# A change to a kernel

A Trainium2 kernel in raw Bass. Each change is traced through the code before it is run; then its result is given, and at the end why.

## The inputs

From the reference program:

~~~python
D_MODEL = 1024
BATCH = 1
SEQ = 256
DEPTH = 2
GRID_W = 64
CTX_LEN = 256
N_MIXERS = 2
NORM_EPS = 1e-6
N_MOD = 6
SSD_D_INNER = 2 * D_MODEL
SSD_HEAD_DIM = 64
SSD_N_HEADS = SSD_D_INNER // SSD_HEAD_DIM
SSD_N_GROUPS = 4
SSD_D_STATE = 128
SSD_CONV = 5
SSD_CHUNK = 128
SSD_CONV_DIM = SSD_D_INNER + 2 * SSD_N_GROUPS * SSD_D_STATE
SSD_IN_DIM = SSD_D_INNER + SSD_CONV_DIM + 2 * SSD_N_HEADS
ATT_HEAD_DIM = 64
ATT_Q_HEADS = D_MODEL // ATT_HEAD_DIM
ATT_KV_HEADS = 4
ATT_GROUP = ATT_Q_HEADS // ATT_KV_HEADS
ATT_Q_BLOCK = 128
ATT_SCALE = ATT_HEAD_DIM ** -0.5
ROPE_THETA = 10000.0
ATT_QKV_DIM = (ATT_Q_HEADS + 2 * ATT_KV_HEADS) * ATT_HEAD_DIM
MOE_GROUPS = 4
MOE_EXPERTS_PER_GROUP = 8
MOE_EXPERTS = MOE_GROUPS * MOE_EXPERTS_PER_GROUP
MOE_TOP_K = 2
MOE_D_FF = D_MODEL // 2
MOE_ROW_BLOCK = 256
N_SSD_LAYERS = (DEPTH + 1) // 2
N_ATT_LAYERS = DEPTH // 2
kernel_name = "hybrid_ssd_gqa_hmoe_dit"
~~~

The reference program's inputs, by name, type and shape:

~~~text
x: float32 [1, 256, 1024]
c: float32 [1, 1024]
ctx: float32 [1, 256, 1024]
c_ctx: float32 [1024]
mod_w: float32 [2, 1024, 6144]
mod_b: float32 [2, 6144]
norm1_g: float32 [2, 1024]
norm2_g: float32 [2, 1024]
ssd_w_in: float32 [1, 1024, 5184]
ssd_conv_w: float32 [1, 5, 3072]
ssd_conv_b: float32 [1, 3072]
ssd_dt_bias: float32 [1, 2, 32]
ssd_a_log: float32 [1, 2, 32]
ssd_d: float32 [1, 32]
ssd_norm_g: float32 [1, 2048]
ssd_w_out: float32 [1, 2048, 1024]
att_w_qkv: float32 [1, 1024, 1536]
att_q_gain: float32 [1, 64]
att_k_gain: float32 [1, 64]
att_w_o: float32 [1, 1024, 1024]
moe_w_group: float32 [2, 1024, 4]
moe_b_group: float32 [2, 4]
moe_w_router: float32 [2, 1024, 32]
moe_b_router: float32 [2, 32]
moe_w_gate: float32 [2, 32, 1024, 512]
moe_w_up: float32 [2, 32, 1024, 512]
moe_w_down: float32 [2, 32, 512, 1024]
~~~

## The kernel

This version passes the check below. Parts that the changes do not touch are left out, as marked.

~~~python
from contextlib import ExitStack
import numpy as np
import concourse.bass as bass
from concourse import mybir
ALU = mybir.AluOpType
ACT = mybir.ActivationFunctionType
AX = mybir.AxisListType.X
F32 = mybir.dt.float32
I32 = mybir.dt.int32
U32 = mybir.dt.uint32
P = 128
D = 1024
KD = D // P
SEQ = 256
NT = 2 * SEQ // P
# ... lines 16 to 19 left out
COLS = 512
MODU = NMOD * D // COLS
MODC = 4 * COLS
MODG = NMOD * D // MODC
DI = 2048
HEADS, HD, GROUPS, NS = 32, 64, 4, 128
HG = HEADS // GROUPS
TAPS = 5
XBC = DI + 2 * GROUPS * NS
NCH = XBC // P
GW = DI // GROUPS
QH, KVH = 16, 4
E, EG, EPG, F = 32, 4, 8, 512
BR = 64
C_ID, C_LE, C_GT, C_GE, C_LT, C_ONE, C_IOTA = (i * P for i in range(7))
# ... lines 35 to 41 left out
C_N = C_PICK + 8
SKIP = 8192
def overflow_blocks(tokens):
    return (2 * tokens - 1) // BR
def consts_array():
# ... lines 47 to 50 left out
    for half, w, r in np.ndindex(2, 2, 2):
        pick[32 * (2 * w + half) + r, half, w, r] = 1
    e = np.broadcast_to(np.arange(E)[None], (P, E))
    half, row = np.divmod(np.arange(P)[:, None], BR)
    to = 2 * (np.arange(E)[None] * BR + row) + half - SKIP
    return np.concatenate([*parts, tok, e, e * BR, np.zeros((P, P)), row, to, pick.reshape(P, 8)], 1).astype(np.float32)
def rope_array():
    half = HD // 2
# ... lines 59 to 64 left out
def hybrid_block(nc, a, out):
    ctx = ExitStack()
    with ctx:
        def sem(name):
            return ctx.enter_context(nc.semaphore(name))
        def sb(name, shape, dt=F32):
            return ctx.enter_context(nc.sbuf_tensor(name, shape, dt))
        def dram(name, shape):
            return nc.dram_tensor(name, shape, F32, kind="Internal").ap()
        RING3 = 3 * SLOT
        mem = sb("mem", [P, RING3 + 38912])
        def region(at, size, pattern=None, parts=P, **dims):
            v = mem[0:parts, at:at + size]
            return v.rearrange(pattern, **dims) if pattern else v
        A0 = RING3
        A_XROW, A_AT, A_BCT, A_Y, A_H, A_WORK = A0, A0 + 8192, A0 + 12288, A0 + 18432, A0 + 26624, A0 + 30720
        ring_at = [0, SLOT, 2 * SLOT, A0, A0 + SLOT, A0 + 2 * SLOT]
        consts = sb("consts", [P, C_N])
        smalls = sb("smalls", [P, 512])
        sm_at = [0]
        def small(size, pattern=None, **dims):
            v = smalls[:, sm_at[0]:sm_at[0] + size]
            sm_at[0] += size
            assert sm_at[0] <= 512
            return v.rearrange(pattern, **dims) if pattern else v
        ident = consts[:, C_ID:C_ID + P]
# ... lines 91 to 96 stand in the diff
        for u in range(XBC // COLS):
            mine, other = (0, 2) if u % 2 == 0 else (2, 0)
# ... lines 99 to 101 left out
        U_EARLY = {unit: n for n, unit in enumerate(early)}
        U_Z = len(early)
        U_WOUT = U_Z + 4
# ... lines 105 to 111 left out
        order6 = [order3[(first6 - U_Z + j) % 3] for j in range(3)] + [3, 4, 5]
        def slot_of(n):
            if n < U_Z:
                return early_slots[n]
            return order3[(n - U_Z) % 3] if n < first6 else order6[(n - first6) % 6]
# ... lines 117 to 126 left out
        z_mm = sem("z_mm")
# ... lines 128 to 155 left out
        def unit(n, pattern="p (k n) -> p k n", **dims):
            dims = dims or {"k": KD}
            at = ring_at[slot_of(n)]
            return mem[:, at:at + SLOT].rearrange(pattern, **dims)
        def unit_wait(eng, n):
            eng.wait_ge(ring_in[slot_of(n)], 16 * use_of[n])
# ... lines 162 to 200 left out
        mhalf = small(4)
# ... lines 202 to 207 left out
        def bc(v, axis, n):
            v = v.unsqueeze(axis)
            return v.to_broadcast([n if i == axis else m for i, m in enumerate(v.shape)])
        def link(dve, ins):
            chain[0] += 1
            ins.then_inc(dve_chain, 1)
            dve.wait_ge(dve_chain, chain[0])
        mrow = region(A_Y, 1024, "p (b n) -> p b n", b=2)
        mbias = region(A_Y + 1024, 1024, "p (b n) -> p b n", b=2)
        NG = 2 * MODG
        mod_zero = sem("mod_zero")
        mod_ev = sem("mod_ev")
# ... lines 220 to 273 left out
        xin = region(A_H, NT * D, "p (t d) -> p t d", t=NT)
        xn = [region(at, 4096, "p (t d) -> p t d", t=NT) for at in (A_Y + 4096, A_WORK)]
        aT = [region(at, 4096, "p (k n) -> p k n", k=KD) for at in (A_AT, A_BCT + 6144)]
# ... lines 277 to 353 left out
        def norm1_pe(pe, l):
            if l:
                pe.wait_ge(moe_out, 1)
            for i in range(8):
                s, kp = divmod(i, 4)
# ... lines 359 to 364 left out
                for kk in range(2):
                    for t in range(2):
                        c = kk * SEQ + t * P
                        tp = nc.tensor.transpose(psum[N1B[i % 6]][:, c:c + P], xn[l][:, 2 * s + t, 2 * kp + kk::KD],
                                                 ident)
                tp.then_inc(n1_tp, 1)
        def mod_cols_pe(pe):
            pe.wait_ge(mod_ev, 1)
            for k in range(KD):
                for half in range(2):
                    mm = nc.tensor.matmul(psum[6][64 * half:64 * half + 64, 4 * k:4 * k + 4], lhsT=mrow[:, 0, k::KD],
# ... lines 376 to 382 stand in the diff
        PADW = SEQ + TAPS - 1
        cin = region(A_WORK, 4 * PADW, "p (b s n) -> p b s n", b=2, s=2)
        cacc = region(A_WORK + 1040, 1024, "p (b n) -> p b n", b=2)
        cxT = region(A_WORK + 2064, 1024, "p (b n) -> p b n", b=2)
        convw = region(A_WORK + 3088, NCH * TAPS, "p (c j) -> p c j", c=NCH)
        convb = region(A_WORK + 3208, NCH)
        wdt = region(A_Y + 3072, KD * 64, "p (k n) -> p k n", k=KD)
        sw_in = sem("sw_in")
        cv_pad = sem("cv_pad")
        cv_in = sem("cv_in")
        cv_out = sem("cv_out")
        cv_silu = sem("cv_silu")
        cv_tp = sem("cv_tp")
        cv_row = sem("cv_row")
        DECAYS_AT = 3
        NROW = 20
        def conv_pe(pe):
            def transposes(c):
                pe.wait_ge(cv_silu, c + 1)
                if c >= 2:
                    pe.wait_ge(cv_row, c - 1)
                for t in range(NT):
                    src = cxT[:, c % 2, t * P:(t + 1) * P] if c < 16 else BT[:, c - 16, t * P:(t + 1) * P]
                    tp = nc.tensor.transpose(psum[4 + c % 2][:, t * P:(t + 1) * P], src, ident)
# ... lines 407 to 410 left out
            for c in range(NCH):
                if c == DECAYS_AT:
                    decay_pe(pe)
                if c % 4 == 0:
                    unit_wait(pe, U_EARLY["xbc", c // 4])
                w = unit(U_EARLY["xbc", c // 4])
                if c >= 2:
                    pe.wait_ge(cv_in, c - 1)
                for k in range(KD):
                    mm = nc.tensor.matmul(psum[c % 2][:, :], lhsT=w[:, k, (c % 4) * P:(c % 4 + 1) * P],
                                          rhs=aT[0][:, k, :], start=(k == 0), stop=(k == KD - 1))
                mm.then_inc(cv_mm, 1)
                if 2 <= c < NROW + 2:
                    transposes(c - 2)
                mod_pe(pe, mod_after(c))
        def conv_act(act):
            act.wait_ge(cv_pad, 2)
# ... lines 428 to 433 stand in the diff
                        act.wait_ge(cv_out, c - 1)
                    nc.scalar.activation(cin[:, c % 2, :, 2:2 + SEQ], psum[c % 2][:, :].rearrange(
                        "p (s n) -> p s n", s=2), ACT.Copy).then_inc(cv_in, 1)
                if 1 <= c < NCH + 1:
                    d = c - 1
                    act.wait_ge(cv_out, d + 1)
                    if 2 <= d < 16:
                        act.wait_ge(cv_tp, d - 1)
                    to = cxT[:, d % 2, :] if d < 16 else BT[:, d - 16, :] if d < 20 else CT[:, d - 20, :]
                    nc.scalar.activation(to, cacc[:, d % 2, :], ACT.Silu, bias=convb[:, d:d + 1]).then_inc(cv_silu, 1)
# ... lines 444 to 450 stand in the diff
            for b in range(2):
                nc.vector.memset(cin[:, b, :, :], 0.0).then_inc(cv_pad, 1)
            dve.wait_ge(sw_in, 16 * 5)
            for c in range(NCH):
                if c == DECAYS_AT:
                    decay_dve(dve)
                dve.wait_ge(cv_in, c + 1)
                if c >= 2:
                    dve.wait_ge(cv_silu, c - 1)
# ... lines 460 to 465 left out
                        link(dve, st)
                st.then_inc(cv_out, 1)
# ... lines 468 to 474 stand in the diff
        dtb = region(A_WORK + 5632, 64)
        alog = region(A_WORK + 5696, 64)
        nega = region(A_WORK + 5760, 64)
        dt_mm = sem("dt_mm")
        dt_x = sem("dt_x")
        dt_u = sem("dt_u")
        dt_w = sem("dt_w")
        dt_l = sem("dt_l")
# ... lines 483 to 488 stand in the diff
            for t in range(NT):
                for k in range(KD):
                    mm = nc.tensor.matmul(psum[7][:, t * 64:(t + 1) * 64], lhsT=aT[0][:, k, t * P:(t + 1) * P],
                                          rhs=wdt[:, k, :], start=(k == 0), stop=(k == KD - 1))
            mm.then_inc(dt_mm, 1)
        def dt_dve(dve):
            x, r, w, m, u, lg = tmp6
            dve.wait_ge(dt_mm, 1)
            link(dve, nc.vector.tensor_tensor(x.rearrange("p (t n) -> p t n", t=NT),
                                              psum[7][:, 0:256].rearrange("p (t n) -> p t n", t=NT),
                                              bc(dtb, 1, NT), ALU.add))
# ... lines 500 to 510 left out
            link(dve, nc.vector.tensor_tensor(w, w, u, ALU.mult))
# ... lines 512 to 521 stand in the diff
            x, r, w, m, u, lg = tmp6
            act.wait_ge(sw_in, 16 * 5)
            nc.scalar.activation(nega, alog, ACT.Exp).then_inc(dt_u, 1)
            act.wait_ge(dt_x, 1)
            nc.scalar.activation(u, w, ACT.Exp, scale=-1.0).then_inc(dt_u, 1)
            act.wait_ge(dt_w, 1)
            nc.scalar.activation(lg, w, ACT.Ln).then_inc(dt_l, 1)
        def decay_act(act):
            for d in range(2):
                act.wait_ge(ex_mm, d + 1)
                nc.scalar.activation(EX[:, d].rearrange("p t w h -> p (t w h)"), psum[7][:, 0:384],
                                     ACT.Exp).then_inc(ex_ev, 1)
        def decay_pe(pe):
# ... lines 535 to 562 stand in the diff
        sc_mix = sem("sc_mix")
        sc_y = sem("sc_y")
# ... lines 565 to 700 stand in the diff
        gn_ms = sem("gn_ms")
        gn_rs = sem("gn_rs")
        gn_y = sem("gn_y")
# ... lines 704 to 828 stand in the diff
        mA = region(M0 + 2048, 2048, "p (s d) -> p s d", s=2)
# ... lines 830 to 835 left out
        NR = EG + E
# ... lines 837 to 910 left out
        def norm2_pool(pool, l):
# ... lines 912 to 918 stand in the diff
            mod_wait(pool, NG if l else MODG)
            for s in range(ns):
                pool.dma_start(mA[:, s, :], mod_dram[l, s:s + 1, 4 * D:5 * D].to_broadcast([P, D])).then_inc(n2_in, 16)
                pool.dma_start(mB[:, s, :], mod_dram[l, s:s + 1, 3 * D:4 * D].to_broadcast([P, D])).then_inc(n2_in, 16)
            pool.dma_start(gain2, a["norm2_g"][l:l + 1, :].to_broadcast([P, D])).then_inc(n2_in, 16)
            pool.dma_start(wrt[:, :, 0:EG], a["moe_w_group"][l].rearrange("(p k) n -> p k n", k=KD)).then_inc(n2_in, 16)
            pool.dma_start(wrt[:, :, EG:], a["moe_w_router"][l].rearrange("(p k) n -> p k n", k=KD)).then_inc(n2_in, 16)
            pool.dma_start(brt[:, 0:EG], a["moe_b_group"][l:l + 1, :].to_broadcast([P, EG])).then_inc(n2_in, 16)
            pool.dma_start(brt[:, EG:], a["moe_b_router"][l:l + 1, :].to_broadcast([P, E])).then_inc(n2_in, 16)
            pool.wait_ge(n2_ms, l + 1)
            nc.gpsimd.tensor_tensor(rstd[:, :], ms[:, :], mhalf[:, :], ALU.pow).then_inc(n2_rstd, 1)
            for s in range(ns):
                pool.dma_start(gate2[:, s, :], mod_dram[l, s:s + 1, 5 * D:6 * D].to_broadcast([P, D])).then_inc(n2_g2, 16)
        N2_IN = [16 * 9, 16 * 16]
        def norm2_act(act, l):
            nt, t0 = tiles[l], base_t[l]
            for t in range(nt):
                mixer_done(act, l, t)
                if t == 0 and l == 0:
                    act.wait_ge(gn_tp, 16)
# ... lines 939 to 952 left out
        def norm2_pe(pe, l):
# ... lines 954 to 958 left out
            def logits(t):
# ... lines 960 to 962 left out
                for k in range(KD):
                    mm = nc.tensor.matmul(psum[6][:, t * NR:(t + 1) * NR], lhsT=fT[:, t % 2, k, :], rhs=wrt[:, k, :],
                                          start=(k == 0), stop=(k == KD - 1))
                mm.then_inc(rt_lg, 1)
            for t in range(nt):
                pe.wait_ge(n2_f, t0 + t + 1)
                for half in range(2):
                    if t >= 1:
                        pe.wait_ge((n2_ea, n2_ed)[half], t0 + t)
                    for k in range(4):
                        tp = nc.tensor.transpose(psum[4 + half][:, k * P:(k + 1) * P], frow[:, t % 2, 4 * half + k::KD],
# ... lines 974 to 1113 left out
        HF = F // 2
# ... lines 1115 to 1503 left out
            def turn(i):
                pe.wait_ge(at_p, i + 1)
                if i >= 2:
                    pe.wait_ge(at_pe, i - 1)
                for k in range(NT):
                    tp = nc.tensor.transpose(psum[2 + i % 2][:, k * P:(k + 1) * P], prob[:, i % 2, k * P:(k + 1) * P], ident)
                tp.then_inc(at_pt, 1)
# ... lines 1511 to 1573 left out
        def attn_dve(dve):
# ... lines 1575 to 1614 left out
            def evac(i):
                dve.wait_ge(at_pt, i + 1)
                if i >= 2:
                    dve.wait_ge(at_pv, i - 1)
                V.tensor_copy(probT[:, i % 2].rearrange("p k n -> p (k n)"), psum[2 + i % 2][:, :]).then_inc(at_pe, 1)
# ... lines 1620 to 1637 left out
            for i in range(2 * NTL):
                u, t = divmod(i, NTL)
                cs = slice(u * COLS, (u + 1) * COLS)
# ... lines 1641 to 1666 left out
        def _(sp):
# ... lines 1668 to 1670 left out
            for n in range(U_MOE[0]):
                load_unit(sp, n)
                if n == U_Z + 2:
# ... lines 1674 to 1680 left out
            for t in range(NTL):
                sp.wait_ge(cb_x, NT + t + 1)
                sp.dma_start(out[0, t * P:(t + 1) * P, :], xin[:, t, :]).then_inc(out_st, 16)
            sp.wait_ge(out_st, 16 * NTL)
        @block.gpsimd
        def _(pool):
            pool.dma_start(xin[:, 0:2, :], a["x"][0].rearrange("(t p) d -> p t d", p=P)).then_inc(x_in, 16)
            pool.dma_start(xin[:, 2:4, :], a["ctx"][0].rearrange("(t p) d -> p t d", p=P)).then_inc(x_in, 16)
            pool.dma_start(wdt, a["ssd_w_in"][0, :, DI + XBC:].rearrange("(p k) n -> p k n", k=KD)).then_inc(sw_in, 16)
            pool.dma_start(convw, a["conv_w"]).then_inc(sw_in, 16)
# ... lines 1691 to 1696 stand in the diff
            norm1_pool(pool, 0)
# ... lines 1698 to 1704 stand in the diff
            norm1_rstd_pool(pool, 1)
            attn_pool(pool)
# ... lines 1707 to 1709 left out
        def _(act):
            act.wait_ge(s_c, 32)
            for r in range(2):
                nc.scalar.activation(silu_c[:, :, r], craw[:, r, :], ACT.Silu).then_inc(s_silu_c, 1)
            norm1_square_act(act, 0)
            norm1_act(act, 0)
# ... lines 1716 to 1722 stand in the diff
            norm1_act(act, 1)
            attn_act(act)
# ... lines 1725 to 1727 left out
        def _(pe):
# ... lines 1729 to 1732 left out
            scan_pe(pe)
# ... lines 1734 to 1760 left out
~~~

## The check

Each version is built for the chip and then run in the instruction-level simulator with its race detector on. The run must end, and the outputs must be finite and agree with the reference within bounds. A version can fail by a data race, a semaphore race, a deadlock, NaN or inf, wrong values, a read of memory that it has not written, or a refusal by the build. The simulator fills memory that was never written with NaN and refuses most reads of bytes that still belong to an earlier tile. The race detector takes semaphore waits and drains, with what follows from them, as order. Queue order serves between TensorE's matmuls and transposes, except in the row-tile case below; on another engine it does not order a compute instruction's write after an earlier compute instruction's read, whatever the distance. It also counts as data races, when nothing orders them, two engines on one PSUM bank and 32-partition quadrant, reads included; two matmuls from different row tiles of one tiling mode into one bank and quadrant; and two Pool instructions in which different Q7 cores both read or both write the same 16 partitions, the cores being counted from each operand's start partition. A wait on an engine's compute instruction covers its earlier compute instructions. Most reads of SBUF or PSUM bytes last written under another tensor's name are refused, padding included.

## Change 1, to the kernel above

~~~diff
--- before.py
+++ after.py
@@ -91,6 +91,7 @@
         psum = [ctx.enter_context(nc.psum_tensor(f"bank{i}", [P, COLS], F32)) for i in range(8)]
         mod_dram = dram("mod_dram", [2, 2, NMOD * D])
         f_dram = dram("f_dram", [NT * P, D])
+        ac_dram = dram("ac_dram", [2, NT, GROUPS, HG * P])
         MOD_FIRST = 4
         early = [("mod", q) for q in range(MOD_FIRST)]
         early_slots = [1, 2, 0, 1]
@@ -376,7 +377,7 @@
                                           rhs=consts[:, C_PICK + 4 * half:C_PICK + 4 * half + 4], start=True, stop=True,
                                           skip_group_check=True)
             mm.then_inc(n1_mc, 1)
-        xrow = region(A_XROW, 8192, "p (t c) -> p t c", t=NT)
+        xrow = region(A_XROW, 8192, "p (g t c) -> p g t c", g=GROUPS, t=NT)
         BT = region(A_BCT, 2048, "p (g n) -> p g n", g=GROUPS)
         CT = region(A_BCT + 2048, 2048, "p (g n) -> p g n", g=GROUPS)
         Brow = region(A_BCT + 4096, 2048, "p (t g n) -> p t g n", t=NT, g=GROUPS)
@@ -428,6 +429,11 @@
             for c in range(NCH + 3):
                 if c == DECAYS_AT:
                     decay_act(act)
+                if c == DECAYS_AT + 1:
+                    for d in range(2):
+                        act.wait_ge(ex_ac, d + 1)
+                        act.dma_start(ac_dram[d].rearrange("t g (r n) -> (t g r) n", r=HG), acT[:, d, :]).then_inc(
+                            ac_st, 16)
                 if c < NCH:
                     act.wait_ge(cv_mm, c + 1)
                     if c >= 2:
@@ -444,7 +450,7 @@
                 if 3 <= c < NROW + 3:
                     d = c - 3
                     act.wait_ge(cv_tp, d + 1)
-                    to = xrow[:, :, d * P:(d + 1) * P] if d < 16 else Brow[:, :, d - 16, :]
+                    to = xrow[:, d // 4, :, d % 4 * P:(d % 4 + 1) * P] if d < 16 else Brow[:, :, d - 16, :]
                     nc.scalar.activation(to, psum[4 + d % 2][:, :].rearrange("p (t n) -> p t n", t=NT),
                                          ACT.Copy).then_inc(cv_row, 1)
         def conv_dve(dve):
@@ -468,7 +474,9 @@
                 mod_dve(dve, mod_after(c))
         dtT = A_WORK + 6144
         dt = region(dtT, 256, "p (t d h) -> p t d h", t=NT, d=2)
-        dtA = region(dtT + 256, 256, "p (t d h) -> p t d h", t=NT, d=2)
+        dtA = region(dtT + 256, 256, "p (d t h) -> p d t h", t=NT, d=2)
+        negac = region(A_Y + 7168, 256, "p (d t h) -> p d t h", t=NT, d=2)
+        acT = region(A_Y + 7424, 256, "p (d n) -> p d n", d=2)
         EX = region(dtT + 512, 768, "p (d t w h) -> p d t w h", d=2, t=NT, w=3)
         wend = region(dtT + 1280, 256, "p (d t h) -> p d t h", d=2, t=NT)
         tmp6 = [region(A_WORK + 4096 + 256 * i, 256) for i in range(6)]
@@ -483,6 +491,8 @@
         dt_A = sem("dt_A")
         ex_mm = sem("ex_mm")
         ex_ev = sem("ex_ev")
+        ex_ac = sem("ex_ac")
+        ac_st = sem("ac_st")
         wend_ok = sem("wend_ok")
         def dt_pe(pe):
             pe.wait_ge(sw_in, 16 * 5)
@@ -512,10 +522,14 @@
             dtf = dt.rearrange("p t d h -> p (t d h)")
             link(dve, nc.vector.tensor_tensor(dtf, w, r, ALU.add))
             link(dve, nc.vector.tensor_scalar(nega, nega, -1.0, None, ALU.mult))
-            nc.vector.tensor_tensor(dtA.rearrange("p t d h -> p t (d h)"), dt.rearrange("p t d h -> p t (d h)"),
-                                    bc(nega, 1, NT), ALU.mult).then_inc(dt_A, 1)
+            nc.vector.tensor_tensor(dtA.rearrange("p d t h -> p t d h"), dt,
+                                    bc(nega.rearrange("p (d h) -> p d h", d=2), 1, NT), ALU.mult).then_inc(dt_A, 1)
         def decay_dve(dve):
-            dve.wait_ge(ex_ev, 2)
+            for d in range(2):
+                dve.wait_ge(ex_ev, d + 1)
+                rows = psum[7][:, 0:384].rearrange("p (t w h) -> p t w h", t=NT, w=3)
+                nc.vector.tensor_scalar(negac[:, d], rows[:, :, 0, :], -1.0, None, ALU.mult)
+                nc.vector.tensor_copy(acT[:, d, :], psum[7][:, 384:512]).then_inc(ex_ac, 1)
             for d in range(2):
                 nc.vector.tensor_tensor(wend[:, d], EX[:, d, :, 1, :], dt[:, :, d, :], ALU.mult).then_inc(wend_ok, 1)
         def dt_act(act):
@@ -535,28 +549,45 @@
             pe.wait_ge(dt_A, 1)
             for d in range(2):
                 if d:
-                    pe.wait_ge(ex_ev, 1)
+                    pe.wait_ge(ex_ac, 1)
                 upto, after = ((C_LE, C_GT), (C_GE, C_LT))[d]
                 for t in range(NT):
                     for w, c in enumerate((upto, after, C_ONE)):
                         at = (t * 3 + w) * HEADS
                         mm = nc.tensor.matmul(psum[7][:, at:at + HEADS], lhsT=consts[:, c:c + P],
-                                              rhs=dtA[:, t, d, :], start=True, stop=True)
+                                              rhs=dtA[:, d, t, :], start=True, stop=True)
+                mm = nc.tensor.matmul(psum[7][:, 384:512], lhsT=dtA[:, d].rearrange("p t h -> p (t h)"),
+                                      rhs=consts[:, upto:upto + P], start=True, stop=True)
                 mm.then_inc(ex_mm, 1)
-        y = region(A_Y, 8192, "p (t c) -> p t c", t=NT)
-        h = region(A_H, 4096, "p (d g n) -> p d g n", d=2, g=GROUPS)
-        RU = region(A_WORK, 2048, "p (b r n) -> p b r n", b=2, r=HG)
-        EB = region(A_WORK + 2048, 2048, "p (b r n) -> p b r n", b=2, r=HG)
+        y = region(A_WORK, 4096, "p (b t n) -> p b t n", b=2, t=NT)
         xdt = region(A_WORK + 4096, 1024, "p (b r n) -> p b r n", b=2, r=HG)
         xw = region(A_WORK + 5120, 1024, "p (b r n) -> p b r n", b=2, r=HG)
-        cbm = sb("cbm", [P, P])
         ytmp = region(A_WORK + 7680, COLS)
+        zs = region(A_Y, 1024, "p (b n) -> p b n", b=2)
+        xd = region(A_Y + 1024, 1024, "p (b r n) -> p b r n", b=2, r=HG)
+        acB = region(A_Y + 2048, 2048, "p (b r n) -> p b r n", b=2, r=HG)
+        EB = region(A_Y + 4096, 2048, "p (b r n) -> p b r n", b=2, r=HG)
+        h = region(A_Y + 6144, 1024, "p (d n) -> p d n", d=2)
+        cbm = region(A_Y + 7680, 512, "p (t d n) -> p t d n", t=2, d=2)
+        yT = region(A_XROW, 8192, "p (c n) -> p c n", c=16)
+        otmp = region(A_WORK + 4096, 1024, "p (b n) -> p b n", b=2)
+        gate1 = region(A_BCT, 2048, "p (s d) -> p s d", s=2)
+        dskip = small(HEADS)
+        ngain = small(16)
+        gss = small(16, "p (g t) -> p g t", g=GROUPS)
+        gms = small(16, "p (g t) -> p g t", g=GROUPS)
+        grs = small(16, "p (g t) -> p g t", g=GROUPS)
         STEPS = [(0, 2), (1, 3), (0, 3), (1, 2), (0, 0), (1, 1), (0, 1), (1, 0)]
-        ITEMS = [(d, t, g, s) for s, (d, t) in enumerate(STEPS) for g in range(GROUPS)]
-        sc_ru = sem("sc_ru")
+        FIRST = (0, 1, 4, 5)
+        SK, NH = len(STEPS), len(STEPS) - 2
+        NI = GROUPS * SK
+        ZT = [3, 2, 1, 0]
+        GATED = {2: 0, 3: 1, 6: 2, 7: 3}
+        sc_in = sem("sc_in")
+        sc_ac = [sem(f"sc_ac{i}") for i in range(2)]
         sc_xdt = sem("sc_xdt")
         sc_xw = sem("sc_xw")
-        sc_seg = sem("sc_seg")
+        sc_xd = sem("sc_xd")
         sc_cb = sem("sc_cb")
         sc_e = sem("sc_e")
         sc_cbm = sem("sc_cbm")
@@ -565,136 +596,7 @@
         sc_st = sem("sc_st")
         sc_yev = sem("sc_yev")
         sc_h = sem("sc_h")
-        NI = len(ITEMS)
-        NST = NI - 2 * GROUPS
-        def heads(v, g):
-            return v[:, g * HG:(g + 1) * HG]
-        def scan_pool(pool):
-            pool.wait_ge(cv_row, NROW)
-            pool.wait_ge(cv_silu, NCH)
-            pool.wait_ge(wend_ok, 2)
-            for i, (d, t, g, s) in enumerate(ITEMS):
-                b = i % 2
-                x_g = xrow[:, t, g * GW:(g + 1) * GW].rearrange("p (r n) -> p r n", r=HG)
-                if i >= 2:
-                    pool.wait_ge(sc_seg, i - 1)
-                tri = (C_LE, C_GE)[d]
-                nc.gpsimd.tensor_tensor(RU[:, b], bc(heads(dtA[:, t, d], g), 2, P), bc(consts[:, tri:tri + P], 1, HG),
-                                        ALU.mult).then_inc(sc_ru, 1)
-                if i >= 2:
-                    pool.wait_ge(sc_y, i - 1)
-                nc.gpsimd.tensor_tensor(xdt[:, b], x_g, bc(heads(dt[:, t, d], g), 2, HD), ALU.mult).then_inc(sc_xdt, 1)
-                if i < NST:
-                    if i >= 2:
-                        pool.wait_ge(sc_st, i - 1)
-                    nc.gpsimd.tensor_tensor(xw[:, b], x_g, bc(heads(wend[:, d, t], g), 2, HD), ALU.mult).then_inc(
-                        sc_xw, 1)
-        def scan_pe(pe):
-            def head(i):
-                d, t, g, s = ITEMS[i]
-                b = i % 2
-                pe.wait_ge(sc_ru, i + 1)
-                if i >= 2:
-                    pe.wait_ge(sc_e, 2 * (i - 1))
-                c = (C_GT, C_LT)[d]
-                for q in range(2):
-                    mm = nc.tensor.matmul(psum[2 * b + q][:, :], lhsT=consts[:, c:c + P],
-                                          rhs=RU[:, b, 4 * q:4 * q + 4, :].rearrange("p r n -> p (r n)"),
-                                          start=True, stop=True)
-                mm.then_inc(sc_seg, 1)
-                if i >= 1:
-                    pe.wait_ge(sc_cbm, i)
-                nc.tensor.matmul(psum[4][:, 0:P], lhsT=BT[:, g, t * P:(t + 1) * P], rhs=CT[:, g, t * P:(t + 1) * P],
-                                 start=True, stop=True).then_inc(sc_cb, 1)
-            pe.wait_ge(cv_silu, NCH)
-            pe.wait_ge(cv_row, NROW)
-            pe.wait_ge(ex_ev, 2)
-            pe.wait_ge(mod_ev, NG)
-            pe.wait_ge(cv_in, NCH)
-            head(0)
-            for i, (d, t, g, s) in enumerate(ITEMS):
-                if i + 1 < NI:
-                    head(i + 1)
-                b = i % 2
-                pe.wait_ge(sc_mix, i + 1)
-                pe.wait_ge(sc_xdt, i + 1)
-                if i >= 1:
-                    pe.wait_ge(sc_yev, i)
-                if s >= 2:
-                    pe.wait_ge(sc_h, i - 8 + 1)
-                    nc.tensor.matmul(psum[6][:, :], lhsT=CT[:, g, t * P:(t + 1) * P], rhs=h[:, d, g, :],
-                                     start=True, stop=True)
-                for r in range(HG):
-                    mm = nc.tensor.matmul(psum[5][:, r * HD:(r + 1) * HD], lhsT=EB[:, b, r, :], rhs=xdt[:, b, r, :],
-                                          start=True, stop=True)
-                mm.then_inc(sc_y, 1)
-                if i < NST:
-                    pe.wait_ge(sc_xw, i + 1)
-                    if i >= 1:
-                        pe.wait_ge(sc_h, i)
-                    nc.tensor.matmul(psum[7][:, :], lhsT=Brow[:, t, g, :],
-                                     rhs=xw[:, b].rearrange("p r n -> p (r n)"), start=True, stop=True).then_inc(
-                        sc_st, 1)
-        def scan_act(act):
-            for i in range(NI):
-                b = i % 2
-                act.wait_ge(sc_seg, i + 1)
-                if i >= 2:
-                    act.wait_ge(sc_y, i - 1)
-                for q in range(2):
-                    nc.scalar.activation(EB[:, b, 4 * q:4 * q + 4, :].rearrange("p r n -> p (r n)"),
-                                         psum[2 * b + q][:, :], ACT.Exp).then_inc(sc_e, 1)
-        def scan_dve(dve):
-            def tail(i):
-                d, t, g, s = ITEMS[i]
-                first = s in (0, 1, 4, 5)
-                y_g = y[:, t, g * GW:(g + 1) * GW]
-                dve.wait_ge(sc_y, i + 1)
-                if s < 2:
-                    nc.vector.tensor_copy(y_g, psum[5][:, :]).then_inc(sc_yev, 1)
-                else:
-                    link(dve, nc.vector.tensor_tensor(ytmp.rearrange("p (r n) -> p r n", r=HG),
-                                                      psum[6][:, :].rearrange("p (r n) -> p r n", r=HG),
-                                                      bc(heads(EX[:, d, t, 0], g), 2, HD), ALU.mult))
-                    nc.vector.tensor_tensor(y_g if first else ytmp, ytmp, psum[5][:, :],
-                                            ALU.add).then_inc(sc_yev, 1)
-                    dve.wait_ge(sc_yev, i + 1)
-                    if not first:
-                        link(dve, nc.vector.tensor_tensor(y_g, y_g, ytmp, ALU.add))
-                if i < NST:
-                    dve.wait_ge(sc_st, i + 1)
-                    if s < 2:
-                        nc.vector.tensor_copy(h[:, d, g, :], psum[7][:, :]).then_inc(sc_h, 1)
-                    else:
-                        hv = h[:, d, g, :].rearrange("p (r n) -> p r n", r=HG)
-                        link(dve, nc.vector.tensor_tensor(hv, hv, bc(heads(EX[:, d, t, 2], g), 2, HD), ALU.mult))
-                        nc.vector.tensor_tensor(h[:, d, g, :], h[:, d, g, :], psum[7][:, :], ALU.add).then_inc(sc_h, 1)
-            for i, (d, t, g, s) in enumerate(ITEMS):
-                b = i % 2
-                dve.wait_ge(sc_cb, i + 1)
-                if i >= 1:
-                    dve.wait_ge(sc_mix, i)
-                m = (C_LE, C_GE)[d]
-                nc.vector.tensor_tensor(cbm[:, :], psum[4][:, 0:P], consts[:, m:m + P], ALU.mult).then_inc(sc_cbm, 1)
-                dve.wait_ge(sc_cbm, i + 1)
-                dve.wait_ge(sc_e, 2 * i + 2)
-                nc.vector.tensor_tensor(EB[:, b], EB[:, b], bc(cbm[:, :], 1, HG), ALU.mult).then_inc(sc_mix, 1)
-                if i >= 1:
-                    tail(i - 1)
-            tail(NI - 1)
-        yT = region(A_XROW, 8192, "p (c n) -> p c n", c=16)
-        zs = region(A_WORK, 1024, "p (b n) -> p b n", b=2)
-        dskip = region(A_WORK + 1024, HEADS)
-        ngain = region(A_WORK + 1056, 16)
-        gss = region(A_WORK + 1072, 16, "p (g t) -> p g t", g=GROUPS)
-        gms = region(A_WORK + 1088, 16, "p (g t) -> p g t", g=GROUPS)
-        grs = region(A_WORK + 1104, 16, "p (g t) -> p g t", g=GROUPS)
-        gjunk = region(A_WORK + 4096, NT * COLS, "p (t n) -> p t n", t=NT)
-        otmp = region(A_WORK + 2048, 1024, "p (b n) -> p b n", b=2)
-        gate1 = region(A_BCT, 2048, "p (s d) -> p s d", s=2)
         fin_in = sem("fin_in")
-        fin_xd = sem("fin_xd")
-        fin_add = sem("fin_add")
         z_silu = sem("z_silu")
         z_mul = sem("z_mul")
         gn_ss = sem("gn_ss")
@@ -704,125 +606,278 @@
         gn_tp = sem("gn_tp")
         gn_T = sem("gn_T")
         m1_x = sem("m1_x")
-        def finish_pool(pool):
-            pool.wait_ge(sc_mix, NI)
-            pool.wait_ge(sc_xdt, NI)
-            pool.dma_start(dskip, a["ssd_d"].to_broadcast([P, HEADS])).then_inc(fin_in, 16)
-            pool.dma_start(ngain, a["norm_cols"]).then_inc(fin_in, 16)
-            pool.wait_ge(fin_in, 32)
-            for t in range(NT):
-                xv = xrow[:, t, :].rearrange("p (r n) -> p r n", r=HEADS)
-                nc.gpsimd.tensor_tensor(xv, xv, bc(dskip, 2, HD), ALU.mult).then_inc(fin_xd, 1)
-            pool.wait_ge(sc_y, NI)
-            pool.wait_ge(sc_h, NST)
-            for s, name in enumerate(("x", "ctx")):
-                pool.dma_start(xin[:, 2 * s:2 * s + 2, :], a[name][0].rearrange("(t p) d -> p t d", p=P)).then_inc(
-                    fin_in, 16)
+        def heads(v, g):
+            return v[:, g * HG:(g + 1) * HG]
+        def firsts(i):
+            g, k = divmod(i, SK)
+            return 4 * g + sum(f < k for f in FIRST)
+        def scan_pool(pool):
+            pool.wait_ge(wend_ok, 2)
+            pool.wait_ge(sc_in, 32)
+            for i in range(NI):
+                g, k = divmod(i, SK)
+                d, t = STEPS[k]
+                b = i % 2
+                if k == 0:
+                    pool.wait_ge(cv_row, 4 * (g + 1))
+                x_g = xrow[:, g, t, :].rearrange("p (r n) -> p r n", r=HG)
+                if i >= 2:
+                    pool.wait_ge(sc_y, i - 1)
+                nc.gpsimd.tensor_tensor(xdt[:, b], x_g, bc(heads(dt[:, t, d], g), 2, HD), ALU.mult).then_inc(sc_xdt, 1)
+                if k < NH:
+                    n = NH * g + k
+                    if n >= 2:
+                        pool.wait_ge(sc_st, n - 1)
+                    nc.gpsimd.tensor_tensor(xw[:, n % 2], x_g, bc(heads(wend[:, d, t], g), 2, HD), ALU.mult).then_inc(
+                        sc_xw, 1)
+                if k in FIRST:
+                    if i >= 4:
+                        pool.wait_ge(sc_yev, i - 3)
+                    nc.gpsimd.tensor_tensor(xd[:, firsts(i) % 2], x_g, bc(heads(dskip, g), 2, HD), ALU.mult).then_inc(
+                        sc_xd, 1)
+                if k == 1 and g:
+                    grs_pool(pool, g - 1)
+            pool.wait_ge(sc_cb, 4 * GROUPS)
+            for s in range(2):
                 pool.dma_start(gate1[:, s, :], mod_dram[0, s:s + 1, 2 * D:3 * D].to_broadcast([P, D])).then_inc(
                     fin_in, 16)
-            for g in range(GROUPS):
-                pool.wait_ge(gn_ms, g + 1)
-                nc.gpsimd.tensor_tensor(grs[:, g, :], gms[:, g, :], mhalf[:, :], ALU.pow).then_inc(gn_rs, 1)
+            grs_pool(pool, GROUPS - 1)
+        def grs_pool(pool, g):
+            pool.wait_ge(gn_ms, g + 1)
+            nc.gpsimd.tensor_tensor(grs[:, g, :], gms[:, g, :], mhalf[:, :], ALU.pow).then_inc(gn_rs, 1)
+        def scan_pe(pe):
+            def gate(n, part):
+                g = n // NT
+                if part == 0:
+                    if n % NT == 0:
+                        unit_wait(pe, U_Z + g)
+                    if n >= 2:
+                        pe.wait_ge(z_silu, n - 1)
+                w = unit(U_Z + g)
+                t = ZT[n % NT]
+                for k in range(4 * part, 4 * part + 4):
+                    mm = nc.tensor.matmul(psum[n % 2][:, :], lhsT=aT[0][:, k, t * P:(t + 1) * P], rhs=w[:, k, :],
+                                          start=(k == 0), stop=(k == KD - 1))
+                if part:
+                    mm.then_inc(z_mm, 1)
+            def cb(i):
+                g, k = divmod(i, SK)
+                t = STEPS[k][1]
+                if k == 0:
+                    pe.wait_ge(cv_silu, 20 + g + 1)
+                n = firsts(i)
+                if n:
+                    pe.wait_ge(sc_cbm, n)
+                nc.tensor.matmul(psum[4][:, 0:P], lhsT=BT[:, g, t * P:(t + 1) * P], rhs=CT[:, g, t * P:(t + 1) * P],
+                                 start=True, stop=True).then_inc(sc_cb, 1)
+            pe.wait_ge(cv_in, NCH)
+            pe.wait_ge(ex_ev, 2)
+            for i in range(NI):
+                g, k = divmod(i, SK)
+                d, t = STEPS[k]
+                b = i % 2
+                if i == 0:
+                    cb(0)
+                gate(i // 2, k % 2)
+                if (i + 1) % SK in FIRST and i + 1 < NI:
+                    cb(i + 1)
+                if i >= 1:
+                    pe.wait_ge(sc_yev, i)
+                if k >= 2:
+                    pe.wait_ge(sc_h, NH * g + k - 1)
+                    nc.tensor.matmul(psum[6][:, :], lhsT=CT[:, g, t * P:(t + 1) * P], rhs=h[:, d, :],
+                                     start=True, stop=True)
+                pe.wait_ge(sc_mix, i + 1)
+                pe.wait_ge(sc_xdt, i + 1)
+                for r in range(HG):
+                    mm = nc.tensor.matmul(psum[5][:, r * HD:(r + 1) * HD], lhsT=EB[:, b, r, :], rhs=xdt[:, b, r, :],
+                                          start=True, stop=True)
+                mm.then_inc(sc_y, 1)
+                if k < NH:
+                    n = NH * g + k
+                    if k == 0:
+                        pe.wait_ge(cv_row, 16 + g + 1)
+                    pe.wait_ge(sc_xw, n + 1)
+                    if n >= 1:
+                        pe.wait_ge(sc_h, n)
+                    nc.tensor.matmul(psum[7][:, :], lhsT=Brow[:, t, g, :],
+                                     rhs=xw[:, n % 2].rearrange("p r n -> p (r n)"), start=True, stop=True).then_inc(
+                        sc_st, 1)
+                if g and k >= 4:
+                    turn(pe, g - 1, k - 4)
+        def turn(pe, g, q):
+            i = 4 * g + q
+            if q == 0:
+                pe.wait_ge(gn_y, NT * (g + 1))
+            if i >= 2:
+                pe.wait_ge(gn_T, i - 1)
+            for t in range(NT):
+                tp = nc.tensor.transpose(psum[2 + i % 2][:, t * P:(t + 1) * P], y[:, g % 2, t, q * P:(q + 1) * P], ident)
+            tp.then_inc(gn_tp, 1)
+        WB = [0, 1, 4, 5, 6, 7, 2, 3]
         def finish_pe(pe):
-            def gate(g):
-                unit_wait(pe, U_Z + g)
-                w = unit(U_Z + g)
-                for t in range(NT):
-                    i = NT * g + t
-                    if i >= 2:
-                        pe.wait_ge(z_silu, i - 1)
-                    for k in range(KD):
-                        mm = nc.tensor.matmul(psum[i % 2][:, :], lhsT=aT[0][:, k, t * P:(t + 1) * P], rhs=w[:, k, :],
-                                              start=(k == 0), stop=(k == KD - 1))
-                    mm.then_inc(z_mm, 1)
-            def turn(g):
-                pe.wait_ge(gn_y, NT * (g + 1))
-                for q in range(4):
-                    i = 4 * g + q
-                    if i >= 2:
-                        pe.wait_ge(gn_T, i - 1)
-                    for t in range(NT):
-                        tp = nc.tensor.transpose(psum[2 + i % 2][:, t * P:(t + 1) * P],
-                                                 y[:, t, g * GW + q * P:g * GW + (q + 1) * P], ident)
-                    tp.then_inc(gn_tp, 1)
-            pe.wait_ge(sc_e, 2 * NI)
-            gate(0)
-            for g in range(GROUPS):
-                if g + 1 < GROUPS:
-                    gate(g + 1)
-                turn(g)
-            pe.wait_ge(gn_T, 16)
-            pe.wait_ge(z_silu, 16)
-            pe.wait_ge(sc_yev, NI)
-            pe.wait_ge(sc_h, NST)
+            pe.wait_ge(z_silu, NT * GROUPS)
+            pe.wait_ge(sc_cbm, 4 * GROUPS)
+            pe.wait_ge(gn_T, 12)
             for n in range(4):
                 half, part = divmod(n, 2)
+                if n == 1:
+                    for q in range(4):
+                        turn(pe, GROUPS - 1, q)
+                    pe.wait_ge(gn_T, 16)
                 unit_wait(pe, U_WOUT + n)
                 w = unit(U_WOUT + n)
                 for t in range(NT):
+                    if n == 0 and t == 3:
+                        pe.wait_ge(sc_yev, NI)
+                    if n == 2 and t == 0:
+                        pe.wait_ge(sc_h, NH * GROUPS)
                     for c in range(8):
-                        mm = nc.tensor.matmul(psum[4 - 4 * half + t][:, :], lhsT=yT[:, 8 * part + c, t * P:(t + 1) * P],
+                        mm = nc.tensor.matmul(psum[WB[4 * half + t]][:, :], lhsT=yT[:, 8 * part + c, t * P:(t + 1) * P],
                                               rhs=w[:, c, :], start=(part == 0 and c == 0), stop=(part == 1 and c == 7))
                     mm.then_inc(wout_mm, 1)
-        def finish_act(act):
-            def square(g):
-                act.wait_ge(z_mul, NT * (g + 1))
-                if g:
-                    act.wait_ge(gn_ss, NT * g)
-                for t in range(NT):
-                    nc.scalar.activation(gjunk[:, t], y[:, t, g * GW:(g + 1) * GW], ACT.Square,
-                                         accum_out=gss[:, g, t:t + 1]).then_inc(gn_ss, 1)
-            def evac(g):
-                for i in range(4 * g, 4 * g + 4):
-                    act.wait_ge(gn_tp, i + 1)
-                    nc.scalar.activation(yT[:, i, :], psum[2 + i % 2][:, :], ACT.Identity,
-                                         scale=ngain[:, i:i + 1]).then_inc(gn_T, 1)
-            act.wait_ge(fin_in, 32)
-            act.wait_ge(sc_mix, NI)
-            act.wait_ge(sc_seg, NI)
-            for g in range(GROUPS):
-                for t in range(NT):
-                    i = NT * g + t
-                    act.wait_ge(z_mm, i + 1)
+        def scan_act(act):
+            def load(i):
+                g, k = divmod(i, SK)
+                d, t = STEPS[k]
+                act.dma_start(acB[:, i % 2].rearrange("p r n -> p (r n)"),
+                              ac_dram[d, t, g:g + 1, :].to_broadcast([P, HG * P])).then_inc(sc_ac[i % 2], 16)
+            def silu(n):
+                act.wait_ge(z_mm, n + 1)
+                if n >= 2:
+                    act.wait_ge(z_mul, n - 1)
+                    act.wait_ge(gn_ss, n - 1)
+                nc.scalar.activation(zs[:, n % 2, :], psum[n % 2][:, :], ACT.Silu).then_inc(z_silu, 1)
+            def square(n):
+                g, t = n // NT, ZT[n % NT]
+                act.wait_ge(z_mul, n + 1)
+                nc.scalar.activation(zs[:, n % 2, :], y[:, g % 2, t, :], ACT.Square,
+                                     accum_out=gss[:, g, t:t + 1]).then_inc(gn_ss, 1)
+            def evac(i):
+                g = i // 4
+                act.wait_ge(sc_xdt, SK * (g + 1))
+                act.wait_ge(sc_xw, NH * (g + 1))
+                act.wait_ge(sc_xd, 4 * (g + 1))
+                act.wait_ge(gn_tp, i + 1)
+                nc.scalar.activation(yT[:, i, :], psum[2 + i % 2][:, :], ACT.Identity,
+                                     scale=ngain[:, i:i + 1]).then_inc(gn_T, 1)
+            act.wait_ge(ac_st, 32)
+            act.wait_ge(cv_tp, 16)
+            act.wait_ge(sc_in, 32)
+            act.wait_ge(dt_mm, 1)
+            for i in range(2):
+                load(i)
+            for i in range(NI + 3):
+                g, k = divmod(i, SK)
+                if i < NI:
+                    d, t = STEPS[k]
+                    b = i % 2
+                    act.wait_ge(sc_ac[b], 16 * (i // 2 + 1))
                     if i >= 2:
-                        act.wait_ge(z_mul, i - 1)
-                    nc.scalar.activation(zs[:, i % 2, :], psum[i % 2][:, :], ACT.Silu).then_inc(z_silu, 1)
-                if g == 0:
-                    act.wait_ge(fin_add, NT)
-                square(g)
-                if g >= 1:
-                    evac(g - 1)
-            evac(GROUPS - 1)
-        def finish_dve(dve):
-            for t in range(NT):
-                dve.wait_ge(fin_xd, t + 1)
-                nc.vector.tensor_tensor(y[:, t, :], y[:, t, :], xrow[:, t, :], ALU.add).then_inc(fin_add, 1)
-            dve.wait_ge(fin_add, NT)
-            def mul(g):
-                for t in range(NT):
-                    i = NT * g + t
-                    dve.wait_ge(z_silu, i + 1)
-                    y_g = y[:, t, g * GW:(g + 1) * GW]
-                    nc.vector.tensor_tensor(y_g, y_g, zs[:, i % 2, :], ALU.mult).then_inc(z_mul, 1)
-            def norm(g):
+                        act.wait_ge(sc_y, i - 1)
+                    for r in range(HG):
+                        hd = g * HG + r
+                        ex = nc.scalar.activation(EB[:, b, r, :], acB[:, b, r, :], ACT.Exp,
+                                                  bias=negac[:, d, t, hd:hd + 1])
+                    ex.then_inc(sc_e, 1)
+                    if i + 2 < NI:
+                        act.wait_ge(sc_e, i + 1)
+                        load(i + 2)
+                if i >= 2 and i % 2 == 0 and i // 2 - 1 < NT * GROUPS:
+                    silu(i // 2 - 1)
+                for kk, j in GATED.items():
+                    if i >= kk + 3 and (i - kk - 3) % SK == 0:
+                        square(4 * ((i - kk - 3) // SK) + j)
+                if g and k in (6, 7):
+                    evac(4 * (g - 1) + k - 6)
+                if g >= 2 and k in (0, 1):
+                    evac(4 * (g - 2) + k + 2)
+            for i in range(12, 16):
+                evac(i)
+        def scan_dve(dve):
+            def masks(i):
+                k = i % SK
+                n = firsts(i)
+                tb = STEPS[k][1] % 2
+                dve.wait_ge(sc_cb, n + 1)
+                if i >= 2:
+                    dve.wait_ge(sc_mix, i)
+                for d, m in enumerate((C_LE, C_GE)):
+                    op = nc.vector.tensor_tensor(cbm[:, tb, d, :], psum[4][:, 0:P], consts[:, m:m + P], ALU.mult)
+                op.then_inc(sc_cbm, 1)
+                dve.wait_ge(sc_cbm, n + 1)
+            def mix(i):
+                d, t = STEPS[i % SK]
+                b = i % 2
+                if i % SK in FIRST:
+                    masks(i)
+                dve.wait_ge(sc_e, i + 1)
+                nc.vector.scalar_tensor_tensor(EB[:, b], EB[:, b], 1.0, bc(cbm[:, t % 2, d, :], 1, HG), ALU.min,
+                                               ALU.mult).then_inc(sc_mix, 1)
+            def tail(i):
+                g, k = divmod(i, SK)
+                d, t = STEPS[k]
+                y_g = y[:, g % 2, t, :]
+                n = firsts(i)
+                if k in FIRST and g >= 2:
+                    dve.wait_ge(gn_tp, 4 * (g - 1))
+                dve.wait_ge(sc_y, i + 1)
+                if k < 2:
+                    dve.wait_ge(sc_xd, n + 1)
+                    nc.vector.tensor_tensor(y_g, psum[5][:, :], xd[:, n % 2].rearrange("p r n -> p (r n)"),
+                                            ALU.add).then_inc(sc_yev, 1)
+                else:
+                    link(dve, nc.vector.tensor_tensor(ytmp.rearrange("p (r n) -> p r n", r=HG),
+                                                      psum[6][:, :].rearrange("p (r n) -> p r n", r=HG),
+                                                      bc(heads(EX[:, d, t, 0], g), 2, HD), ALU.mult))
+                    if k in FIRST:
+                        link(dve, nc.vector.tensor_tensor(ytmp, ytmp, psum[5][:, :], ALU.add))
+                        dve.wait_ge(sc_xd, n + 1)
+                        nc.vector.tensor_tensor(y_g, ytmp, xd[:, n % 2].rearrange("p r n -> p (r n)"),
+                                                ALU.add).then_inc(sc_yev, 1)
+                    else:
+                        nc.vector.tensor_tensor(ytmp, ytmp, psum[5][:, :], ALU.add).then_inc(sc_yev, 1)
+                        dve.wait_ge(sc_yev, i + 1)
+                        link(dve, nc.vector.tensor_tensor(y_g, y_g, ytmp, ALU.add))
+                if k < NH:
+                    dve.wait_ge(sc_st, NH * g + k + 1)
+                    if k < 2:
+                        nc.vector.tensor_copy(h[:, d, :], psum[7][:, :]).then_inc(sc_h, 1)
+                    else:
+                        hv = h[:, d, :].rearrange("p (r n) -> p r n", r=HG)
+                        link(dve, nc.vector.tensor_tensor(hv, hv, bc(heads(EX[:, d, t, 2], g), 2, HD), ALU.mult))
+                        nc.vector.tensor_tensor(h[:, d, :], h[:, d, :], psum[7][:, :], ALU.add).then_inc(sc_h, 1)
+                if k in GATED:
+                    n = 4 * g + GATED[k]
+                    dve.wait_ge(z_silu, n + 1)
+                    nc.vector.tensor_tensor(y_g, y_g, zs[:, n % 2, :], ALU.mult).then_inc(z_mul, 1)
+            def mean(g):
                 dve.wait_ge(gn_ss, NT * (g + 1))
                 nc.vector.tensor_scalar(gms[:, g, :], gss[:, g, :], 1.0 / GW, EPS, ALU.mult, ALU.add).then_inc(gn_ms, 1)
+            def norm(g):
                 dve.wait_ge(gn_rs, g + 1)
                 for t in range(NT):
-                    y_g = y[:, t, g * GW:(g + 1) * GW]
+                    y_g = y[:, g % 2, t, :]
                     nc.vector.tensor_scalar(y_g, y_g, grs[:, g, t:t + 1], None, ALU.mult).then_inc(gn_y, 1)
-            mul(0)
-            for g in range(GROUPS):
-                norm(g)
-                if g + 1 < GROUPS:
-                    mul(g + 1)
-            dve.wait_ge(fin_in, 16 * 6)
+            mix(0)
+            for i in range(NI):
+                g, k = divmod(i, SK)
+                if i + 1 < NI:
+                    mix(i + 1)
+                tail(i)
+                if g and k == 1:
+                    mean(g - 1)
+                if g and k == 2:
+                    norm(g - 1)
+            mean(GROUPS - 1)
+            norm(GROUPS - 1)
+        def finish_dve(dve):
+            dve.wait_ge(fin_in, 32)
             for i in range(2 * NT):
                 half, t = divmod(i, NT)
                 cs = slice(half * COLS, (half + 1) * COLS)
                 dve.wait_ge(wout_mm, 2 * NT * half + NT + t + 1)
-                link(dve, nc.vector.tensor_tensor(otmp[:, i % 2, :], psum[4 - 4 * half + t][:, :], gate1[:, t // 2, cs],
-                                                  ALU.mult))
+                link(dve, nc.vector.tensor_tensor(otmp[:, i % 2, :], psum[WB[i]][:, :], gate1[:, t // 2, cs], ALU.mult))
                 nc.vector.tensor_tensor(xin[:, t, cs], xin[:, t, cs], otmp[:, i % 2, :], ALU.add).then_inc(m1_x, 1)
         M0 = A_BCT
         gate2 = region(M0, 2048, "p (s d) -> p s d", s=2)
@@ -912,7 +967,7 @@
             ns = (2, 1)[l]
             if l == 0:
                 pool.wait_ge(sc_y, NI)
-                pool.wait_ge(sc_st, NST)
+                pool.wait_ge(sc_st, NH * GROUPS)
                 pool.wait_ge(gn_tp, 16)
             else:
                 pool.wait_ge(at_otp, 4)
@@ -1691,6 +1746,8 @@
             pool.dma_start(convb, a["conv_b"]).then_inc(sw_in, 16)
             for v, name in ((dtb, "ssd_dt_bias"), (alog, "ssd_a_log")):
                 pool.dma_start(v, a[name].rearrange("a d h -> a (d h)").to_broadcast([P, 64])).then_inc(sw_in, 16)
+            pool.dma_start(dskip, a["ssd_d"].to_broadcast([P, HEADS])).then_inc(sc_in, 16)
+            pool.dma_start(ngain, a["norm_cols"]).then_inc(sc_in, 16)
             pool.wait_ge(mod_zero, 1)
             for g in range(2):
                 mod_bias_pool(pool, g)
@@ -1698,7 +1755,6 @@
             norm1_rstd_pool(pool, 0)
             mod_pool(pool)
             scan_pool(pool)
-            finish_pool(pool)
             norm2_pool(pool, 0)
             moe_pool(pool, 0)
             norm1_pool(pool, 1)
@@ -1716,7 +1772,6 @@
             dt_act(act)
             conv_act(act)
             scan_act(act)
-            finish_act(act)
             norm2_act(act, 0)
             moe_act(act, 0)
             norm1_square_act(act, 1)
~~~

### Trace

1. The hunks, in order:
- `ac_dram` [2, 4, 4, 1024] is added.
- `xrow` becomes (g, t, c), and the `cv_row` copy follows it.
- `conv_act` stores `acT` to `ac_dram` at c = 4 (`ex_ac`, `ac_st`).
- `dtA` becomes (d, t, h); `negac` sits at A_Y+7168 and `acT` at A_Y+7424.
- `decay_dve` reads `psum[7]`; `decay_pe` adds a matmul into columns 384:512 and waits on `ex_ac`.
- `y` moves to A_WORK. `zs`, `xd`, `acB`, `EB`, `h` and `cbm` move into A_Y. 96 words join `smalls`.
- The scan goes group by group, with gate, norm and turns folded in; output banks come from `WB`.
- The `xin` reload goes, `fin_in` drops to 32, and `sc_in` is new.

2. Bank 7 in the decay phase: can two engines meet on it? DVE reads after `dve.wait_ge(ex_ev, d + 1)`, so after ACT. PE rewrites it for d = 1 after `pe.wait_ge(ex_ac, 1)`, which covers both DVE reads. ACT's second read follows `ex_mm` 2. The first scan write to bank 7 follows `pe.wait_ge(sc_mix, 1)`, a later DVE instruction. The bank is ordered throughout.

3. Layout of `acT`. `lhsT=dtA[:, d]` has 128 columns (t h), so partition t·32+g·8+r holds that head's running sum per token. The store pattern `(t g r) n` matches it. `load(i)` broadcasts row (d, t, g) after `act.wait_ge(ac_st, 32)`. Each `sc_ac[b]` has one DMA in flight, reissued after `act.wait_ge(sc_e, i + 1)`. `negac` reaches ACT through the `ex_ac` 2 wait in `conv_act`.

4. Reused bytes.
- `negac`, `acT`, `EB`, `h` and `cbm` lie over `xn[0]` (A_Y+4096..8192), which the norm1 transposes read. These precede `ex_mm` on PE, and DVE waits `ex_ev` behind it.
- `acB` covers `wdt` (A_Y+3072), closed by `act.wait_ge(dt_mm, 1)`.
- `y[:, 0, 2]` is A_WORK+1024..1536, over `cin` and `cacc`. `tail(0)` waits `sc_y` 1, which follows `sc_mix` 1 and `sc_e` 1, after all of `conv_act`.
- `yT[:, 4g..4g+3]` equals group g of `xrow`; `evac` waits `sc_xdt` 8(g+1), `sc_xw` 6(g+1) and `sc_xd` 4(g+1).
- `gate1` overwrites `BT` after `sc_cb` 16.
- `zs` and `xd` lie over `mrow` and `mbias`; the lines of `mod_pool` that decide this are left out, as is the running total of `smalls`.

5. The dropped waits `cv_row` NROW and `mod_ev` NG on PE. `cb(0)` writes bank 4, last read by the row copy d = 18 at c = 21. `pe.wait_ge(cv_in, NCH)` names ACT's copy at c = 23, which covers it. `gate(0, 0)` writes bank 0 under the same wait. Banks 5, 6, 7, 2 and 3 are first written after `sc_mix` 1, which follows every `mod_dve`.

6. Double buffers, with numbers.
- `xd`: writers i = 4, 5, 8, 9, 12 replace slots read in `tail` 0, 1, 4, 5, 8. They need `sc_yev` 1, 2, 5, 6, 9, which is i − 3.
- `cbm`: k = 4 (t = 0, slot 0) waits `sc_mix` 4, covering `mix(3)` (t = 2). k = 5 waits 5.
- `h`: k = 2 needs `sc_h` 6g+1 and k = 7 needs 6g+6, both equal to `NH * g + k - 1`. The overwrite at k = 0 of the next group waits `sc_st`, later on PE than the reads at k = 6, 7.
- `ytmp`: the unlinked read at k = 4 increments `sc_yev` 5, which PE waits on before `sc_y` 6, which `tail(5)` waits on.
- `y[:, g % 2]`: g = 2 waits `gn_tp` 4, all turns of group 0.
- `zs`: `square(n)` waits `z_mul` n+1, and `silu(n)` waits `gn_ss` n−1.
- GATED steps 2, 3, 6, 7 have t = 3, 2, 1, 0, equal to `ZT`.

7. Does any cycle form? On ACT, `silu(n)` stands at i = 2n+2, and squares 0..3 at i = 5, 6, 9, 10. `silu(2)` at 6 needs square 0, `silu(4)` at 10 needs square 2; both come earlier in the stream. `mean(0)` after `tail(9)` needs `gn_ss` 4 from ACT i = 10, which needs `sc_y` 9 and `z_mm` 5, both free of `mean`. Pool delivers `xdt` and `xd` for i = 9 before blocking in `grs_pool`. `turn(0, 2)` at PE i = 14 needs `evac(0)` at ACT i = 14, which needs only `sc_y` 13 and `gn_tp` 1. The evacuations run 0 to 11 in the loop (10 and 11 at i = 32, 33), then 12 to 15. `silu(15)` is at 32 and `square(15)` at 34. Every wait is reachable.

8. Output projection. Half 0 uses banks 0, 1, 4, 5, guarded by `z_silu` 16, `sc_cbm` 16 and `sc_yev` NI. Half 1 uses 6, 7, 2, 3, guarded by `sc_yev`, `sc_h` 24 and `gn_T` 16. n = 0 reads `yT` 0..7 under `gn_T` 12. The `xin` reload is unneeded as far as printed, since `h` left A_H.

9. The new decay matrix. The old code took `Exp` of a masked segment sum, never positive. The new line is `activation(EB[:, b, r, :], acB[:, b, r, :], ACT.Exp, bias=negac[...])`, which gives exp(cum[i] − cum[j]) for all 128 × 128 pairs. `dtA` is negative, so on the masked side the argument is positive, up to the chunk's whole |Σ dt·A|. fp32 overflows above about 88.7, which is a mean dt·|A| of 0.69 over 128 tokens; dt = 0.07 with |A| = 10 gives 89.6. There are 64 head-directions over 4 chunks, and one such case is enough. The draw of `ssd_a_log` and `ssd_dt_bias` is not printed. On overflow ACT writes inf into `EB`. The clamp comes one instruction later: `scalar_tensor_tensor(..., 1.0, ..., ALU.min, ALU.mult)` gives min(inf, 1) = 1, times a zero mask, so the final outputs stay finite. The inf still exists in `EB` between `sc_e` and `sc_mix`, and inf on the way counts as a failure. The Trainium skill does not say how the simulator treats it.

10. Weighing. The printed races close on named waits and no deadlock was found. The `smalls` assertion and the `mrow`/`mbias` hand-over rest on omitted lines and carry no verdict. The remaining fault is the unmasked `Exp` of step 9: it does not depend on the schedule, only on one head decaying fast enough, and it would be met in the scan at the first such head. If no head overflows, the version should pass. The forecast is an inf in `EB`.

Verdict before the run: it produces NaN or inf (chance of passing: 38 in 100).

### Result

The version produced NaN or inf.

~~~text
NonfiniteError: dt.float32@mem_set+32768:[[51200, 128], [1, 128]]_acted has 5522 nonfinite elements, 33.70361328125%
~~~

## Trying a fix

Step 9 found it. The row length 51200 puts A_Y at 30720, so `mem_set+32768` is `acB[:, 0, 0, :]`, the `Exp` input. Its 5522 nonfinite results of 16384 fit inside one masked triangle (8128). The argument must be capped at zero before `Exp`.

~~~diff
--- before.py
+++ after.py
@@ -476,5 +476,5 @@
         dt = region(dtT, 256, "p (t d h) -> p t d h", t=NT, d=2)
         dtA = region(dtT + 256, 256, "p (d t h) -> p d t h", t=NT, d=2)
-        negac = region(A_Y + 7168, 256, "p (d t h) -> p d t h", t=NT, d=2)
+        colac = region(A_Y + 7168, 256, "p (d t h) -> p d t h", t=NT, d=2)
         acT = region(A_Y + 7424, 256, "p (d n) -> p d n", d=2)
         EX = region(dtT + 512, 768, "p (d t w h) -> p d t w h", d=2, t=NT, w=3)
@@ -529,5 +529,5 @@
                 dve.wait_ge(ex_ev, d + 1)
                 rows = psum[7][:, 0:384].rearrange("p (t w h) -> p t w h", t=NT, w=3)
-                nc.vector.tensor_scalar(negac[:, d], rows[:, :, 0, :], -1.0, None, ALU.mult)
+                nc.vector.tensor_copy(colac[:, d], rows[:, :, 0, :])
                 nc.vector.tensor_copy(acT[:, d, :], psum[7][:, 384:512]).then_inc(ex_ac, 1)
             for d in range(2):
@@ -589,4 +589,5 @@
         sc_xw = sem("sc_xw")
         sc_xd = sem("sc_xd")
+        sc_gap = sem("sc_gap")
         sc_cb = sem("sc_cb")
         sc_e = sem("sc_e")
@@ -778,7 +779,10 @@
                     for r in range(HG):
                         hd = g * HG + r
-                        ex = nc.scalar.activation(EB[:, b, r, :], acB[:, b, r, :], ACT.Exp,
-                                                  bias=negac[:, d, t, hd:hd + 1])
-                    ex.then_inc(sc_e, 1)
+                        gap = nc.scalar.activation(EB[:, b, r, :], acB[:, b, r, :], ACT.Relu, scale=-1.0,
+                                                   bias=colac[:, d, t, hd:hd + 1])
+                    gap.then_inc(sc_gap, 1)
+                    act.wait_ge(sc_gap, i + 1)
+                    eb = EB[:, b].rearrange("p r n -> p (r n)")
+                    nc.scalar.activation(eb, eb, ACT.Exp, scale=-1.0).then_inc(sc_e, 1)
                     if i + 2 < NI:
                         act.wait_ge(sc_e, i + 1)
~~~

`Relu` yields max(cum[j] − cum[i], 0), and `Exp` of its negative stays between 0 and 1. Kept pairs have a nonnegative gap, so their value is unchanged. The `sc_gap` wait orders the eight writes before the in-place read, and `sc_e` still covers the `acB` reads. The risk lies in later items that the first run never reached, above all the `mrow` and `mbias` bytes under `zs` and `xd`, whose last uses are partly left out. Chance of passing: 76 in 100.

The patched version passed the check.

The run confirms that capping the argument before `Exp` removes the overflow; the patched version was not run on a chip. It cures the fault and keeps every part of the change. `ALU.min` with 1.0 is now redundant. The reload of `acB` still waits for `sc_e`, the in-place `Exp` included, although the `Relu` writes behind `sc_gap` are its last readers, so the wait covers more than the reload needs. The `mrow` and `mbias` risk did not show.

## Why change 1 failed

The deciding rule comes from the message: a nonfinite activation result stops the run, before the clamp `ALU.min` at 1.0 executes. A clamp downstream therefore cannot excuse an overflow in the `Exp` itself.

The kernel before the change masked first: `RU` times the `C_GT`/`C_LT` matmul gave a sum that was never positive.

By the code, min(inf, 1) times a zero mask is 0, so likely only the checker objects; not run on a chip.

The trace in hindsight. Step 9 decided it, and its main arithmetic holds: 88.7 / 128 is 0.69, and 0.07 × 10 × 128 is 89.6. Its bound is slightly off: cum[i] − cum[j] on the masked side sums at most 127 tokens, not the chunk's whole 128, so the mean needed is 0.70 and the example gives 88.9, still above 88.7. Step 7 says that `evac(0)` "needs only" `sc_y` 13 and `gn_tp` 1, which is too narrow: it also waits for `sc_xdt` 8, `sc_xw` 6 and `sc_xd` 4, which Pool delivers before it blocks in `grs_pool`, so no cycle follows.

The result settles both doubts of step 9: the unprinted draw does overflow, and the simulator stops on an intermediate inf. Steps 4 and 10 left the `smalls` total and the `mrow`/`mbias` hand-over open on left-out lines. The build went through, which settles `smalls`; the patched version keeps the placement of `zs` and `xd` and passes, which clears it for the simulator only.

To carry over. When a change replaces a masked segment sum by a difference of running sums fed to `ACT.Exp`, bound the argument on the masked side against about 88.7, and where it can pass that, check that a mask or clamp stands before the `Exp`, not after it.
